# A change to a kernel

A Trainium2 kernel in raw Bass. Each change is traced through the code before it is run; then its result is given, and at the end why.

## The inputs

From the reference program:

~~~python
D_MODEL = 1024
BATCH = 1
SEQ = 256
DEPTH = 1
N_MIXERS = 4
EPS = 1e-6
CONV_WIDTH = 31
HGRN_EXPAND = 128
HGRN_HEADS = D_MODEL // HGRN_EXPAND
HGRN_CHUNK = 64
POOL_WINDOWS = (2, 4, 8, 16)
POOL_GROUPS = len(POOL_WINDOWS)
POOL_DIM = D_MODEL // POOL_GROUPS
SB_HEADS = 16
SB_HEAD_DIM = D_MODEL // SB_HEADS
SB_BLOCK = 128
MOE_GROUPS = 4
MOE_EXPERTS_PER_GROUP = 8
MOE_EXPERTS = MOE_GROUPS * MOE_EXPERTS_PER_GROUP
MOE_TOP_K = 2
MOE_HIDDEN = D_MODEL // 2
MOE_BLOCK = 128
DEPTH_2 = 2
N_A = DEPTH_2 // 2
N_B = DEPTH_2 - N_A
H_A = 16
NOPE_A = 64
ROPE_A = 32
V_A = 64
Q_LORA = 768
KV_LORA = 256
WIDTH_A = H_A * V_A
QBLOCK = 128
H_B = 16
HD_B = 64
WIDTH_B = H_B * HD_B
MOBA_BLOCK = 256
MOBA_TOPK = 3
QCHUNK = 8
THETA = 10000.0
LN_EPS = 1e-5
RMS_EPS = 1e-6
ALPHA = (2 * DEPTH_2) ** 0.25
BETA = (8 * DEPTH_2) ** (-0.25)
_drawn_inputs = setup_inputs
def setup_inputs(seed=0):
    out = dict(first_inputs(seed))
    for name, value in second_inputs(seed + 1).items():
        if name != "x":
            out[name + "_2"] = value
    return out
def setup_inputs(seed=0):
    import zlib
    import numpy as np
    out = dict(_drawn_inputs(seed))
    spreads = {}
    factors = {'ada_b': 3.007,
     'norm_mix_g': 5.403,
     'conv_b_in': 8.0,
     'conv_b_dw': 7.356,
     'conv_ln_g': 4.909,
     'conv_ln_b': 6.692,
     'moe_b_rg': 8.0,
     'moe_b_re': 8.0,
     'mla_q_norm_2': 8.0,
     'mla_kv_norm_2': 8.0}
    for name, (base, spread) in spreads.items():
        noise = np.random.default_rng([zlib.crc32(name.encode()), seed]).standard_normal(out[name].shape)
        drawn = base * np.exp(spread * noise) if base else spread * noise
        out[name] = __import__('jax').numpy.asarray(drawn.astype(out[name].dtype))
    for name, factor in factors.items():
        out[name] = (out[name] * factor).astype(out[name].dtype)
    return out
~~~

## The kernel

This version passes the check below. Parts that the changes do not touch are left out, as marked.

~~~python
from contextlib import ExitStack
import numpy as np
import concourse.bass as bass
from concourse import mybir
ALU = mybir.AluOpType
ACT = mybir.ActivationFunctionType
F32 = mybir.dt.float32
I32 = mybir.dt.int32
AX = mybir.AxisListType
P = 128
T = 256
NT = T // P
D = 1024
KD = D // P
TAPS = 31
EXPERTS = 32
GROUPS = 4
PER_GROUP = EXPERTS // GROUPS
CHOICES = GROUPS + EXPERTS
HIDDEN = 512
KF = HIDDEN // P
SLOTS_A = 2 * T
WIN = 64
PADDED = SLOTS_A + WIN
NOWHERE = SLOTS_A
BIG = 1e30
EPS = 1e-6
LN_EPS = 1e-5
ALPHA = 4 ** 0.25
HEADS = 16
NOPE, ROPE = 64, 32
QK = NOPE + ROPE
HD = 64
KQ = 768 // P
KKV = 256 // P
SCALE_A = QK ** -0.5
SCALE_B = HD ** -0.5
SLOT = 4096
RING = 9
RING_C = 7
BODY = 3
LOOPS = EXPERTS // BODY
PEELED = EXPERTS - LOOPS * BODY
PE_TAPS = (3, 3, 3, 3, 3, 3, 3, 5)
POOL_TAPS = (8, 8, 8, 8, 8, 8, 8, 6)
PRODUCTS = 3
LAST = KD - 1
PE_ORDER = (0, 1, 2, 3, 4, LAST, 5, 6)
DIAGS = 8
SPLIT = 640
PAIRS = HEADS // 2
GATES_AT = 5
GATE_PARTS = (8, 8, 6, 6, 4)
OUT_PARTS = {6: (0, 1), 7: (1, 2), 8: (2, 4), 9: (4, 6)}
C_IDENT, C_ONES = 0, P
TOK_GROUPS = ((0, 4), (4, 7), (7, 8))
R_STRICT, R_IOTA = 0, P
R_IOTA32 = R_IOTA
R_IOTA2 = P + SLOTS_A
R_COLS = 2 * P + SLOTS_A
A_MASK, A_COS, A_SIN = 0, T, 2 * T
A_COLS = 3 * T
B_COLS = 2 * T
VECTORS = [("ada_b", 48), ("conv_b_in", 16), ("norm_mix_g", 8), ("norm_ffn_g", 8), ("final_g", 8),
           ("conv_b_dw", 8), ("conv_ln_g", 8), ("conv_ln_b", 8), ("c", 8), ("mla_q_norm_2", 6),
           ("mla_kv_norm_2", 2), ("ln_g_2", 16), ("ln_b_2", 16), ("conv_w_dw", TAPS * KD)]
COL = {}
# ... lines 68 to 71 left out
PAR = _at
def two_blocks(nc, A, out):
    with ExitStack() as ctx:
        def sb(name, shape, dt=F32):
            return ctx.enter_context(nc.sbuf_tensor(name, shape, dt))
        sems = {}
        def sem(name):
            if name not in sems:
                sems[name] = ctx.enter_context(nc.semaphore(name))
            return sems[name]
        R0 = RING * SLOT
        R = R0 + KD * T
        arena = sb("arena", [P, R + 13312])
        consts = sb("consts", [P, 2 * P])
        par = sb("par", [P, PAR])
        mod = sb("mod", [P, 48])
# ... lines 88 to 90 left out
        ps = [ctx.enter_context(nc.psum_tensor(f"bank{i}", [P, 512], F32)) for i in range(8)]
        def area(off, k, n):
            return arena[:, off:off + k * n].rearrange("p (k n) -> p k n", k=k)
        ident = consts[:, C_IDENT:C_IDENT + P]
        ones = consts[:, C_ONES:C_ONES + P]
        def col(name, j=0):
            return par[:, COL[name] + j:COL[name] + j + 1]
        a1, a2 = der[:, 8:16], der[:, 16:24]
        own = der[:, 28:40].rearrange("p (b q) -> p b q", b=BODY)
        eps6, eps5 = der[:, 24:25], der[:, 25:26]
        xT = area(R0, KD, T)
        sq = area(R + 2048, KD, T)
        h = area(R + 4096, KD, T)
        u = area(R + 6144, KD, TAPS - 1 + T)
        y = area(R + 8432, KD, T)
        sg = area(R + 10480, 4, T)
        diag = area(R, DIAGS, P)
        cact = area(R + 12288, KD, 32)
        ada_rows = arena[:, R + 1024:R + 1536]
        pool_sum = area(R + 1536, 2, T)
        product = area(R + 11504, PRODUCTS, T)
        std = arena[:, R + 6144:R + 6144 + T]
        h2_tok = area(R + 6656, NT, D)
        small = arena[:, R + 9216:R + 10240]
        sel = area(R + 10240, NT, SLOTS_A)
        rc = arena[:, R + 12544:R + 12544 + R_COLS]
        wr = arena[:, R + 8704:R + 8704 + KD * CHOICES].rearrange("p (k n) -> p k n", k=KD)
        logit_rows = small[0:CHOICES, 640:640 + T]
        wr2 = area(R + 6144, KD, CHOICES)
        shift_row, shift_all = small[0:1, 940:940 + CHOICES], small[:, 900:900 + CHOICES]
        squares, square_sums, std_tok, rstd_tok = (small[:, 976:982].rearrange("p (t g) -> p t g", t=NT), small[:, 984:986],
                                                   small[:, 986:988], small[:, 988:990])
        waste = area(R + 2048, NT, D)
        xg = area(R, KD, PADDED)
        xw = [area(R + 4608 + b * KD * WIN, KD, WIN) for b in range(BODY)]
        weighted = [area(R + 12288 + b * NT * P, NT, P) for b in range(BODY)]
        silu_g = arena[0:WIN, R + 8704:R + 8704 + HIDDEN]
        hid = arena[0:WIN, R + 6144:R + 6144 + HIDDEN]
        turned_e = [arena[:, R + 10240 + b * 512:R + 10752 + b * 512] for b in range(BODY)]
# ... lines 130 to 150 left out
        raw_b = area((RING_C + 1) * SLOT, KD, T)
        turned = area((RING_C + 1) * SLOT + 2048, KD, T)
        x_rows = area(R, NT, D)
        affine = area((RING_C + 1) * SLOT, 4, D)
        stats = area(R + 12312, NT, 20)
        def slot(s, k=KD, n=512):
            return arena[:, s * SLOT:s * SLOT + k * n].rearrange("p (k n) -> p k n", k=k)
        use, fills, reads = {}, [0] * 8, [0] * 8
        def plan(name, b, readers=1, counted=1):
            use[name] = (b, fills[b], reads[b], reads[b] + readers)
            fills[b] += counted
            reads[b] += readers
        plan("ms1", 3)
        for i in range(4):
            plan(("ada", i), i % 2)
            plan(("mod", i), 2)
        for j in range(KD):
            plan(("glu_a", j), 2 * (j % 2))
            plan(("glu_g", j), 2 * (j % 2) + 1)
        for j in range(KD):
            plan(("conv", j), 4 + j % 4, counted=0)
        plan("late", 0, counted=0)
        for i, b in ((4, 1), (6, 2), (8, 6)):
            plan(("ada", i), b)
            plan(("mod", i), b)
        plan("mean1", 4, readers=0)
        plan("var1", 5)
        for j in range(KD):
# ... lines 179 to 193 left out
        BEFORE_EXPERTS = list(reads)
# ... lines 195 to 237 left out
        def may_fill(pe, name):
            b, _, before, _ = use[name]
            if before:
                pe.wait_ge(sem(f"bank{b}_read"), before)
            return ps[b]
        def filled(eng, name):
            b, n, _, _ = use[name]
            eng.wait_ge(sem(f"bank{b}_full"), n + 1)
            return ps[b]
        def full(name):
            return sem(f"bank{use[name][0]}_full")
        def read(name):
            return sem(f"bank{use[name][0]}_read")
        def moved(eng, name):
            b, _, _, after = use[name]
            eng.wait_ge(sem(f"bank{b}_read"), after)
        def partly_moved(eng, name, n):
            b, _, before, _ = use[name]
            eng.wait_ge(sem(f"bank{b}_read"), before + n)
        def adds_before(m):
            j = next(c for c in range(KD) if m < sum(POOL_TAPS[:c + 1]))
            return m - j if m > sum(POOL_TAPS[:j]) else m - j + 1
        def adds_through(j):
            return sum(POOL_TAPS[:j + 1]) - (j + 1)
        def rows_of(i):
            return arena[:, R + 4608:R + 5120] if i == 10 else ada_rows
        def whole(s, n=SLOT):
            return arena[:, s * SLOT:s * SLOT + n]
        chunks = []
        def chunk(name, s, parts, last):
            chunks.append((name, s, parts, last))
# ... lines 269 to 278 left out
        CHUNKS_A = len(chunks)
        assert CHUNKS_A % RING == 0
        def next_c():
            return (RING_C - 1 + len(chunks) - CHUNKS_A) % RING_C
# ... lines 283 to 308 left out
        for i, (name, s, parts, _) in enumerate(chunks):
            if i == CHUNKS_A:
                EXPERT_BASE = list(count)
# ... lines 312 to 316 left out
        def arrived(eng, name):
            eng.wait_ge(sem(f"slot{place[name]}"), landed[name])
            return place[name]
# ... lines 320 to 322 left out
        GU_BANK, Y_BANK, T_BANK = ps[0], ps[1], ps[2]
        ACC = ps[4:8]
        C_T = BODY
        expert_w = [A["w_expert_gate"], A["w_expert_up"], A["w_expert_down"]]
        def overflow(eng):
            eng.wait_ge(sem("table_ready"), 1)
            most = eng.value_load(table[0:1, EXPERTS:EXPERTS + 1], min_val=0, max_val=T)
            return most > WIN
        S_P1, S_P2, S_W1, S_W2 = 1000, 1002, 1004, 1006
        block = ctx.enter_context(nc.Block())
        @block.sync
        def _(sp):
            def load(i):
                _, s, parts, _ = chunks[i]
                for dst, src in parts:
                    sp.dma_start(dst, src).then_inc(sem(f"slot{s}"), 16)
            for i in range(CHUNKS_A):
                if i >= RING:
                    filled(sp, chunks[i - RING][3])
                if chunks[i][0] == ("ada", 3):
                    half = SLOT // 2
                    s = chunks[i][1]
                    sp.dma_start(whole(s, half), A["w_ada"][3][:, 0:half]).then_inc(sem("ada_half"), 16)
                    sp.dma_start(arena[:, s * SLOT + half:(s + 1) * SLOT], A["w_ada"][3][:, half:SLOT]) \
                        .then_inc(sem(f"slot{s}"), 16)
                else:
                    load(i)
                if chunks[i][0] == ("ada", 0):
                    sp.dma_start(arena[:, R0:R], A["x_columns"]).then_inc(sem("x_in"), 16)
            def load_matrix(e, b, m):
                s = 3 * b + m
                src = expert_w[m][bass.ds(e, 1)].rearrange("e p n -> p (e n)")
                sp.dma_start(whole(s), src).then_inc(sem(f"slot{s}"), 16)
            for e in range(BODY):
                for m in range(3):
                    filled(sp, chunks[CHUNKS_A - RING + 3 * e + m][3])
                    load_matrix(e, e, m)
            def refill(e, b, freed_gate_up, freed_down):
                sp.wait_ge(gu_full, freed_gate_up)
                load_matrix(e + BODY, b, 0)
                load_matrix(e + BODY, b, 1)
                if freed_down is not None:
                    sp.wait_ge(y_full, freed_down)
                    load_matrix(e + (BODY - 1), (b - 1) % BODY, 2)
            for b in range(BODY):
# ... lines 368 to 371 left out
            for b in range(PEELED):
                e = (LOOPS - 1) * BODY + b
                refill(e, b, e + 1, e)
            sp.wait_ge(y_full, EXPERTS - BODY)
            load_matrix(EXPERTS - 1, PEELED - 1, 2)
            with sp.If(overflow(sp)):
                sp.wait_ge(y_full, EXPERTS)
                with sp.Fori(0, EXPERTS) as e:
                    sp.wait_ge(sem("over_done"), e * 3 + 1)
                    for m in range(3):
                        sp.dma_start(whole(m), expert_w[m][bass.ds(e, 1)].rearrange("e p n -> p (e n)")) \
                            .then_inc(sem("over_in"), 16)
                sp.wait_ge(sem("over_done"), 3 * EXPERTS + 1)
            for i in range(CHUNKS_A, len(chunks)):
                n = i - CHUNKS_A
# ... lines 387 to 389 left out
                elif s == RING_C - 1:
                    sp.wait_ge(gu_full, LOOPS * BODY)
                elif s < 3 * PEELED:
                    e = LOOPS * BODY + s // 3
                    sp.wait_ge(gu_full if s % 3 < 2 else y_full, e + 1)
                load(i)
            sp.wait_ge(sem("turned"), 2 * KD)
            for layer in range(2):
                for at, name in ((0, "ln_g_2"), (1, "ln_b_2")):
                    sp.dma_start(affine[:, 2 * layer + at, :], A[name][layer:layer + 1, :].broadcast_to((P, D))) \
                        .then_inc(sem("affine_in"), 16)
            for t in range(NT):
                for side, lo, hi in (("left", 0, SPLIT), ("right", SPLIT, D)):
                    sp.wait_ge(sem(f"out_{side}"), t + 1)
                    sp.dma_start(out[0, t * P:(t + 1) * P, lo:hi], x_rows[:, t, lo:hi]) \
                        .then_inc(sem("out_done"), 16)
            sp.wait_ge(sem("out_done"), 16 * 2 * NT)
        @block.gpsimd
        def _(pool):
            pool.wait_ge(sem("consts_in"), 16)
            pool.wait_ge(sem("par_in"), 16)
            made, added = 0, 0
            for c in range(KD):
                j = PE_ORDER[c]
                for w in range(PE_TAPS[j]):
                    if made >= DIAGS:
                        pool.wait_ge(sem("diag_used"), made - DIAGS + 1)
                    pool.tensor_scalar(diag[:, made % DIAGS, :], ident, col("conv_w_dw", w * KD + j), 0.0,
                                       ALU.mult, ALU.add).then_inc(sem("diag_ready"), 1)
                    made += 1
                total_ = pool_sum[:, c % 2, :]
                if c >= 2:
                    pool.wait_ge(sem("sums_used"), c - 1)
                for i in range(1, POOL_TAPS[c]):
                    pool.wait_ge(sem("product_ready"), added + i + 1)
                    if i == 1:
                        left = product[:, added % PRODUCTS, :]
                    else:
                        pool.wait_ge(sem("pool_added"), added + i - 1 - c)
                        left = total_
                    pool.tensor_tensor(total_, left, product[:, (added + i) % PRODUCTS, :], ALU.add) \
                        .then_inc(sem("pool_added"), 1)
                added += POOL_TAPS[c]
            pool.wait_ge(sem("diag_used"), made)
            pool.wait_ge(sem("pool_added"), adds_through(LAST))
# ... lines 435 to 474 left out
            def scale_probs(n):
                pool.wait_ge(sem("sum_inverse"), n // 2 + 1)
                b = n % 4
                pool.tensor_scalar(prob[:, b, 0:P], prob[:, b, 0:P], srec[:, b, 0:1], 0.0, ALU.mult, ALU.add)
                pool.tensor_scalar(prob[:, b, P:3 * P], prob[:, b, P:3 * P], srec[:, b, 1:2], 0.0,
                                   ALU.mult, ALU.add).then_inc(sem("probs_ready"), 1)
# ... lines 481 to 500 left out
                scale_probs(HEADS + i)
            for t in range(NT):
                x = x_rows[:, t, SPLIT:D]
                pool.wait_ge(sem("row_inverse"), NT + t + 1)
                pool.tensor_scalar(x, x, stats[:, t, 12:13], stats[:, t, 15:16], ALU.subtract, ALU.mult) \
                    .then_inc(sem("right_step"), 1)
                pool.wait_ge(sem("right_step"), 2 * t + 1)
                pool.tensor_tensor(x, x, affine[:, 2, SPLIT:D], ALU.mult).then_inc(sem("right_step"), 1)
                pool.wait_ge(sem("right_step"), 2 * t + 2)
                pool.tensor_tensor(x, x, affine[:, 3, SPLIT:D], ALU.add).then_inc(sem("out_right"), 1)
        @block.scalar
        def _(act):
            act.dma_start(par[:, :], A["vectors"]).then_inc(sem("par_in"), 16)
            act.dma_start(consts[:, :], A["k_base"]).then_inc(sem("consts_in"), 16)
            act.dma_start(brow[:, :], A["router_bias"]).then_inc(sem("router_in"), 16)
            def norm_std(name, n, eps):
                bank = filled(act, name)
                to = std if name in ("ms1", "var1", "ms2") else std2
                act.activation(to, bank[:, 0:T], ACT.Sqrt, bias=eps, scale=1.0 / n).then_inc(read(name), 1)
            act.wait_ge(sem("par_in"), 16)
            act.activation(cact[:, :, :], par[:, COL["c"]:COL["c"] + 8].unsqueeze(2).broadcast_to((P, KD, 32)),
                           ACT.Silu).then_inc(sem("c_ready"), 1)
            act.wait_ge(sem("x_in"), 16)
            for j in range(KD):
                act.activation(sq[:, j, :], xT[:, j, :], ACT.Square).then_inc(sem("squared0"), 1)
            def ada_row(i, at, n):
                bank = filled(act, ("ada", i))
                act.activation(rows_of(i)[:, at * P:(at + n) * P], bank[:, 0:n * P], ACT.Copy) \
                    .then_inc(read(("ada", i)), 1)
            ada_row(0, 0, 1)
            act.wait_ge(sem("eps_ready"), 2)
            norm_std("ms1", D, eps6)
            for i in (1, 2):
                ada_row(i, i, 1)
            for i in range(4):
                if i == 3:
                    ada_row(3, 3, 1)
                act.wait_ge(sem("a1_ready"), i + 1)
                act.activation(h[:, 2 * i, :], h[:, 2 * i, :], ACT.Identity, bias=mod[:, 2 * i:2 * i + 1],
                               scale=a1[:, 2 * i:2 * i + 1]).then_inc(sem("h_even"), 1)
            def sigmoid(j):
                bank = filled(act, ("glu_g", j))
                if j >= 4:
                    moved(act, ("glu_a", j - 4))
                act.activation(sg[:, j % 4, :], bank[:, 0:T], ACT.Sigmoid, bias=col("conv_b_in", KD + j)) \
                    .then_inc(read(("glu_g", j)), 1)
            def convolved(j):
                act.wait_ge(sem("sums_used"), j + 1)
                bank = ps[use[("conv", j)][0]]
                act.activation(y[:, j, :], bank[:, 0:T], ACT.Copy).then_inc(read(("conv", j)), 1)
            made = [0]
            def products(j, first, last):
                moved(act, ("glu_a", j))
                for i in range(first, min(last, POOL_TAPS[j])):
                    w, m = PE_TAPS[j] + i, made[0]
                    if m >= PRODUCTS:
                        act.wait_ge(sem("pool_added"), adds_before(m - PRODUCTS))
                    act.activation(product[:, m % PRODUCTS, :], u[:, j, w:w + T], ACT.Copy,
                                   scale=col("conv_w_dw", w * KD + j)).then_inc(sem("product_ready"), 1)
                    made[0] += 1
# ... lines 561 to 573 left out
            convolved(6)
            act.wait_ge(sem("sums_used"), KD)
            bank = ps[use["late"][0]]
            act.activation(y[:, LAST, :], bank[:, 0:T], ACT.Copy).then_inc(read("late"), 1)
            for j in range(KD):
                act.wait_ge(sem("centred1"), j + 1)
                act.activation(sq[:, j, :], y[:, j, :], ACT.Square).then_inc(sem("squared1"), 1)
            norm_std("var1", D, eps6)
            for j in range(KD):
# ... lines 583 to 588 left out
            act.dma_start(rc, A["k_route"]).then_inc(sem("route_in"), 16)
            act.dma_start(arena[:, R + 8704:R + 8704 + KD * CHOICES], A["w_router"][0]).then_inc(sem("router_in"), 16)
            def tok_bank(eng, t, g):
                lo, hi = TOK_GROUPS[g]
                bank = filled(eng, ("tok", 1 if g == 2 else t, g))
                at = t * P if g == 2 else 0
                return bank[:, at:at + (hi - lo) * P]
# ... lines 596 to 614 left out
            def gathered(half, j):
                name = ("gather", half, j)
                bank = filled(act, name)
                act.activation(xg[:, j, half * T:(half + 1) * T], bank[:, 0:T], ACT.Identity,
                               bias=mod[:, 24 + j:25 + j], scale=a2[:, j:j + 1]).then_inc(read(name), 1)
            for j in range(0, KD, 2):
                gathered(0, j)
            def silu(full_sem, n, done):
                act.wait_ge(full_sem, n)
                act.activation(silu_g, GU_BANK[WIN:2 * WIN, :], ACT.Silu).then_inc(done, 1)
            def move_turned(full_sem, n, b, done):
                act.wait_ge(full_sem, n)
                act.activation(turned_e[b], T_BANK[:, :], ACT.Copy).then_inc(done, 1)
# ... lines 628 to 648 left out
            act.dma_start(ac, A["k_mla"]).then_inc(sem("mla_in"), 16)
            act.dma_start(arena[:, R + 12352:R + 12352 + KD * ROPE], A["w_rope"][0]).then_inc(sem("wrope_in"), 16)
            norm_std("ms3", D, eps6)
            for j in range(KQ + KKV):
# ... lines 653 to 682 left out
            def attention(layer):
                for n in range(PAIRS + 1):
                    if n == GATES_AT:
                        for half in range(2):
                            name = ("gates", layer, half)
                            bank = filled(act, name)
                            to = gate[:, 4 + 2 * half:6 + 2 * half, :].rearrange("p j n -> p (j n)")
                            act.activation(to, bank[:, :], ACT.Silu).then_inc(read(name), 1)
                    if n < PAIRS:
                        for i in (2 * n, 2 * n + 1):
# ... lines 693 to 706 left out
            def out_norm(layer):
                for t in range(NT):
                    act.wait_ge(sem("moments_ready"), NT * layer + t + 1)
                    act.activation(stats[:, t, 14:15], stats[:, t, 13:14], ACT.Sqrt, bias=eps5) \
                        .then_inc(sem("row_deviation"), 1)
            def turned_back(t):
                name = ("back", t, 0)
                bank = filled(act, name)
                for j in range(KD // 2):
                    act.activation(xT[:, j, t * P:(t + 1) * P], bank[:, j * P:(j + 1) * P], ACT.Identity,
                                   bias=col("ln_b_2", j), scale=col("ln_g_2", j)).then_inc(read(name), 1)
# ... lines 718 to 740 left out
        def _(pe):
            pe.sem_inc(t_full, C_T)
            pe.wait_ge(sem("consts_in"), 16)
            def total(name, src, tiles, ready):
                bank = may_fill(pe, name)
                for k in range(tiles):
                    ready(k)
                    mm = pe.matmul(bank[:, 0:T], ones, src[:, k, :], start=(k == 0), stop=(k == tiles - 1))
                mm.then_inc(full(name), 1)
            def project(name, w, lo, m, rhs, k0=0, n=T, at=0, part=0, tiles=KD, done=True, ready=None):
                bank = ps[use[name][0]]
                for k in range(tiles):
                    if ready:
                        ready(k)
                    mm = pe.matmul(bank[part:part + m, at:at + n], w[:, k, lo:lo + m], rhs[:, k0 + k, :],
                                   start=(k == 0), stop=(k == tiles - 1))
                if done:
                    mm.then_inc(full(name), 1)
            def ada(first, n):
                pe.wait_ge(sem("c_ready"), 1)
                bank = may_fill(pe, ("ada", first))
                for i in range(n):
                    if first == 3:
                        pe.wait_ge(sem("ada_half"), 16)
                        w = slot(place["ada", 3])
                    else:
                        w = slot(arrived(pe, ("ada", first + i)))
                    for k in range(KD):
                        if first == 3 and k == KD // 2:
                            arrived(pe, ("ada", 3))
                        for c in range(4):
                            mm = pe.matmul(bank[32 * c:32 * c + 32, i * P:(i + 1) * P], cact[:, k, :],
                                           w[:, k, c * P:(c + 1) * P], start=(k == 0), stop=(k == KD - 1),
                                           skip_group_check=True)
                mm.then_inc(full(("ada", first)), 1)
            def ada_columns(first, at, n, to):
                bank = may_fill(pe, ("mod", first))
                moved(pe, ("ada", first))
                for i in range(n):
                    mm = pe.transpose(bank[:, to + i * P:to + (i + 1) * P],
                                      rows_of(first)[:, (at + i) * P:(at + i + 1) * P], ident)
                mm.then_inc(full(("mod", first)), 1)
            for b in range(4, 8):
                pe.matmul(ps[b][:, 0:T], ones, consts[:, 0:T], start=True, stop=True).then_inc(sem("primed"), 1)
            ada(0, 1)
            total("ms1", sq, KD, lambda k: pe.wait_ge(sem("squared0"), k + 1))
            ada(1, 1)
            ada_columns(0, 0, 1, 0)
            ada(2, 1)
            ada_columns(1, 1, 1, 0)
            ada_columns(2, 2, 1, 0)
            ada(3, 1)
            ada_columns(3, 3, 1, 0)
            def glu(j):
                w = slot(arrived(pe, ("glu", j // 2)))
                may_fill(pe, ("glu_a", j))
                project(("glu_a", j), w, (j % 2) * P, P, h,
                        ready=(lambda k: pe.wait_ge(sem("h_odd" if k % 2 else "h_even"), k // 2 + 1))
                        if j == 0 else None)
                may_fill(pe, ("glu_g", j))
                project(("glu_g", j), w, 256 + (j % 2) * P, P, h)
            made = [0]
            def convolve(j):
# ... lines 804 to 806 left out
                else:
                    to = ps[use[("conv", j)][0]][:, 0:T]
                    pe.wait_ge(sem("chain_odd" if j % 2 else "chain_even"), j // 2 + 1)
                pe.wait_ge(sem("u_edge"), 1)
                moved(pe, ("glu_a", j))
                for w in range(n):
                    pe.wait_ge(sem("diag_ready"), made[0] + 1)
                    mm = pe.matmul(to, diag[:, made[0] % DIAGS, :], u[:, j, w:w + T],
                                   start=(j == LAST and w == 0), stop=False, skip_group_check=True)
                    mm.then_inc(sem("diag_used"), 1)
                    made[0] += 1
                if j < LAST:
                    add_sum(j)
            def add_sum(j):
                to = ps[use["late" if j == LAST else ("conv", j)][0]][:, 0:T]
                pe.wait_ge(sem("pool_added"), adds_through(j))
                pe.matmul(to, ident, pool_sum[:, j % 2, :], start=False, stop=True, skip_group_check=True) \
                    .then_inc(sem("sums_used"), 1)
            for j in range(4):
                glu(j)
            for j in range(4):
                convolve(j)
                glu(4 + j)
            mean = use["mean1"][0]
            def add_to_mean(first, last):
                for k in range(first, last):
                    moved(pe, ("conv", k))
                    if k == 0:
                        may_fill(pe, "mean1")
                    mm = pe.matmul(ps[mean][:, 0:T], ones, y[:, k, :], start=(k == 0), stop=(k == KD - 1))
                if last == KD:
                    mm.then_inc(full("mean1"), 1)
# ... lines 839 to 849 left out
            add_to_mean(6, KD)
            total("var1", sq, KD, lambda k: pe.wait_ge(sem("squared1"), k + 1))
            ada(8, 2)
            def proj1(j):
                w = slot(arrived(pe, ("proj1", j // 4)))
                may_fill(pe, ("proj1", j))
                project(("proj1", j), w, (j % 4) * P, P, h,
                        ready=(lambda k: pe.wait_ge(sem("act_ready"), k + 1)) if j == 0 else None)
            def token_major(g):
                lo, hi = TOK_GROUPS[g]
                for t in range(NT):
                    bank = may_fill(pe, ("tok", t, g)) if g < 2 or t == 0 else ps[use["tok", t, g][0]]
                    at = t * P if g == 2 else 0
                    for j in range(lo, hi):
                        moved(pe, ("proj1", j))
                        mm = pe.transpose(bank[:, at + (j - lo) * P:at + (j - lo + 1) * P], xT[:, j, t * P:(t + 1) * P],
                                          ident)
                    if g < 2 or t == 1:
                        mm.then_inc(full(("tok", t, g)), 1)
            def logits(first, last):
                bank = may_fill(pe, "logit_rows") if first == 0 else ps[use["logit_rows"][0]]
                pe.wait_ge(sem("wr2_ready"), 1)
                for k in range(first, last):
                    moved(pe, ("proj1", k))
                    mm = pe.matmul(bank[0:CHOICES, 0:T], wr2[:, k, :], xT[:, k, :], start=(k == 0), stop=(k == KD - 1))
                if last == KD:
                    mm.then_inc(full("logit_rows"), 1)
# ... lines 877 to 890 left out
            moved(pe, "shift_row")
            pe.matmul(bank[:, 0:CHOICES], ones[0:1, :], shift_row, start=True, stop=True).then_inc(full("shift_all"), 1)
            logits(0, 4)
            proj1(7)
# ... lines 895 to 914 left out
            pe.matmul(bank[:, 64:96], ones, picked[:, 0, :], start=True, stop=False)
            pe.matmul(bank[:, 64:96], ones, picked[:, 1, :], start=False, stop=True).then_inc(full("rank"), 1)
            def gather(half):
                for j in range(KD):
                    name = ("gather", half, j)
                    bank = may_fill(pe, name)
                    for t in range(NT):
                        pe.wait_ge(sem("sel_ready"), t + 1)
                        mm = pe.matmul(bank[:, 0:T], h2_tok[:, t, j * P:(j + 1) * P],
                                       sel[:, t, half * T:(half + 1) * T], start=(t == 0), stop=(t == NT - 1))
                    mm.then_inc(full(name), 1)
# ... lines 926 to 928 left out
            def gate_up(b, wu, wg):
                for k in range(KD):
                    for half, w in ((0, wu), (1, wg)):
                        mm = pe.matmul(GU_BANK[half * WIN:(half + 1) * WIN, :], xw[b][:, k, :], w[:, k, :],
                                       start=(k == 0), stop=(k == KD - 1), skip_group_check=True)
                return mm
            def turn(b):
                for t in range(NT):
                    lo = KF * WIN + t * P
                    pe.transpose(T_BANK[:, lo:lo + P], weighted[b][:, t, :], ident)
                for f in range(KF):
                    mm = pe.transpose(T_BANK[:, f * WIN:(f + 1) * WIN], hid[:, f * P:(f + 1) * P],
                                      ident[0:WIN, 0:WIN])
                return mm
            def down(b, w):
                for f in range(KF):
                    for half in range(2):
                        mm = pe.matmul(Y_BANK[half * WIN:(half + 1) * WIN, :], hid_t[b][:, f, :],
                                       w[:, f, half * 512:(half + 1) * 512], start=(f == 0), stop=(f == KF - 1),
                                       skip_group_check=True)
                return mm
            def combine(b, first=False):
                for j in range(4):
                    for half in range(2):
                        rows_ = slice(half * WIN, (half + 1) * WIN)
                        mm = pe.matmul(ACC[2 * half + j // 2][:, (j % 2) * T:(j % 2 + 1) * T],
                                       y_e[rows_, j * P:(j + 1) * P], comb[b][rows_, :],
                                       start=(first and j % 2 == 0), stop=False, skip_group_check=True)
                return mm
            def begin(e, b, uses, first=False):
                pe.wait_ge(win_ready, e + 1)
                pe.wait_ge(sem(f"slot{3 * b}"), uses(3 * b, 0))
                pe.wait_ge(sem(f"slot{3 * b + 1}"), uses(3 * b + 1, 0))
                if not first:
                    pe.wait_ge(hid_ready, e)
                gate_up(b, slot(3 * b + 1), slot(3 * b)).then_inc(gu_full, 1)
            def finish(e, b, uses, second=False, third=False):
                b1, b2 = (b - 1) % BODY, (b - 2) % BODY
                pe.wait_ge(hid_ready, e)
                turn(b1).then_inc(t_full, 1)
                if not second:
                    pe.wait_ge(y_moved, e - 1)
                    combine(b2, first=third)
                pe.wait_ge(sem(f"slot{3 * b1 + 2}"), uses(3 * b1 + 2, -1 if b == 0 else 0))
                pe.wait_ge(t_moved, e)
                down(b1, slot(3 * b1 + 2, KF, D)).then_inc(y_full, 1)
            def last_uses(s, back):
                return (LOOPS + 1 + back) * 16 + EXPERT_BASE[s]
# ... lines 977 to 997 left out
            with pe.If(more):
                with pe.Fori(0, EXPERTS) as e:
                    pe.wait_ge(sem("over_in"), e * 48 + 48)
                    for r in range(3):
# ... lines 1002 to 1009 left out
                        combine(0).then_inc(sem("over_done"), 1)
            total("ms3", sq2, KD, lambda k: pe.wait_ge(sem("squared3"), k + 1))
            for n in range(2):
                w = slot(arrived(pe, ("cq", n)))
                for j in range(4 * n, 4 * n + 4):
                    may_fill(pe, ("cq", j))
                    project(("cq", j), w, (j % 4) * P, P, xT,
                            ready=(lambda k: pe.wait_ge(sem("x_normed"), k + 1)) if j == 0 else None)
            total("msq", sq2, KQ, lambda k: pe.wait_ge(sem("squared5"), k + 1))
            bank = may_fill(pe, "mskv")
            for k in range(KKV):
# ... lines 1021 to 1041 left out
            def pairs(name, w, heads, lo, rhs, k0, tiles):
                bank = may_fill(pe, name)
                for c in range(2):
                    for k in range(tiles):
                        for half in range(2):
                            mm = pe.matmul(bank[half * NOPE:(half + 1) * NOPE, c * T:(c + 1) * T],
                                           w[:, k, heads + 2 * c + half, lo:lo + NOPE], rhs[:, k0 + k, :],
                                           start=(k == 0), stop=(k == tiles - 1), skip_group_check=True)
                mm.then_inc(full(name), 1)
# ... lines 1051 to 1062 left out
            def more_gates(layer, w, lo, n):
                for i in range(lo, lo + n):
                    tile, k = divmod(i, KD)
                    name = ("gates", layer, tile // 2)
                    bank = may_fill(pe, name) if i % (2 * KD) == 0 else ps[use[name][0]]
                    mm = pe.matmul(bank[:, (tile % 2) * T:(tile % 2 + 1) * T], w[:, k, tile * P:(tile + 1) * P],
                                   xT[:, k, :], start=(k == 0), stop=(k == KD - 1), skip_group_check=True)
                    if i % (2 * KD) == 2 * KD - 1:
                        mm.then_inc(full(name), 1)
            def out_part(layer, t, halves, ws, first, last):
                for half in halves:
                    name = ("out", layer, t, half)
                    bank = may_fill(pe, name) if first == 0 else ps[use[name][0]]
                    for k in range(first, last):
                        if t == 0 and half == 0:
                            moved(pe, ("o", layer, k))
                        mm = pe.matmul(bank[:, :], o[:, k, t * P:(t + 1) * P], ws[half][:, k, :],
                                       start=(k == 0), stop=(k == KD - 1), skip_group_check=True)
                    if last == KD:
                        mm.then_inc(full(name), 1)
            def attention(layer, q_of, k_of, ready, w):
                ws = [slot(place["wo", layer, half]) for half in range(2)]
                for n in range(PAIRS + 2):
                    if n < PAIRS:
# ... lines 1087 to 1092 left out
                        for c in range(2):
                            pe.matmul(banks[c][:, P:3 * P], q_of(2 * n + c)[:, P:T], k_of(2 * n + c)[:, 0:T],
                                      start=True, stop=True).then_inc(full(names[c]), 1)
                    if n < len(GATE_PARTS):
                        more_gates(layer, w, sum(GATE_PARTS[:n]), GATE_PARTS[n])
# ... lines 1098 to 1132 left out
            def out_layer(layer):
                ws = [slot(place["wo", layer, half]) for half in range(2)]
                out_part(layer, 0, range(2), ws, OUT_PARTS[max(OUT_PARTS)][1], KD)
                for half in range(2):
                    out_part(layer, 1, (half,), ws, 0, KD)
                    if layer == 0:
                        turn_back(half)
            def turn_back(t):
                pe.wait_ge(sem("row_normed"), t + 1)
                for half in range(2):
                    name = ("back", t, half)
                    bank = may_fill(pe, name)
                    for j in range(4):
                        mm = pe.transpose(bank[:, j * P:(j + 1) * P],
                                          x_rows[:, t, (4 * half + j) * P:(4 * half + j + 1) * P], ident)
                    mm.then_inc(full(name), 1)
            def ready_a(n):
                if n == 0:
                    pe.wait_ge(sem("krope_spread"), 1)
                    for g in range(HEADS // 4):
                        moved(pe, ("kn", g))
                    pe.wait_ge(sem("mla_in"), 16)
                    for t in range(NT):
                        for n in range(2):
                            moved(pe, ("v1", t, n))
                moved(pe, ("qn", n // 2))
                pe.wait_ge(sem("q_ready"), n // 2 + 1)
# ... lines 1160 to 1162 left out
            def layer_ready(k):
                for t in range(NT):
                    partly_moved(pe, ("back", t, k // 4), k % 4 + 1)
# ... lines 1166 to 1187 left out
            def ready_b(n):
                if n == 0:
                    for t in range(NT):
                        for n in range(2):
                            moved(pe, ("v2", t, n))
                pe.wait_ge(sem("turned"), KD + n + 1)
# ... lines 1194 to 1198 left out
        def _(dve):
            steps = [0]
            def then(ins):
                steps[0] += 1
                ins.then_inc(sem("vector_step"), 1)
                dve.wait_ge(sem("vector_step"), steps[0])
            rstd_count = [0]
            def inverse(name, parked):
                moved(dve, name)
                dve.reciprocal(parked, std if name in ("ms1", "var1", "ms2") else std2) \
                    .then_inc(sem("rstd_ready"), 1)
                rstd_count[0] += 1
                dve.wait_ge(sem("rstd_ready"), rstd_count[0])
                return parked
            def rstd_of(name):
                return inverse(name, ps[use[name][0]][:, T:2 * T])
            dve.memset(eps6, EPS).then_inc(sem("eps_ready"), 1)
            dve.memset(eps5, LN_EPS).then_inc(sem("eps_ready"), 1)
            rstd = rstd_of("ms1")
            dve.memset(u[:, :, 0:TAPS - 1], 0.0).then_inc(sem("u_edge"), 1)
            dve.wait_ge(sem("par_in"), 16)
            dve.wait_ge(sem("x_in"), 16)
            for j in range(KD):
                dve.tensor_tensor(h[:, j, :], xT[:, j, :], rstd, ALU.mult).then_inc(sem("x_scaled"), 1)
            def by_side(a, i):
                return a[:, 0:16].rearrange("p (s j) -> p s j", s=2)[:, :, 2 * i:2 * i + 2]
            for i in range(4):
                bank = filled(dve, ("mod", i))
                dve.tensor_tensor(by_side(mod, i),
                                  bank[:, 0:P].rearrange("p (s j n) -> p s j n", s=2, j=2)[:, :, :, 0],
                                  by_side(par, i), ALU.add).then_inc(read(("mod", i)), 1)
                moved(dve, ("mod", i))
                at = slice(2 * i, 2 * i + 2)
                dve.scalar_tensor_tensor(out=a1[:, at], in0=mod[:, 8 + 2 * i:10 + 2 * i], scalar=1.0,
                                         in1=par[:, COL["norm_mix_g"] + 2 * i:COL["norm_mix_g"] + 2 * i + 2],
                                         op0=ALU.add, op1=ALU.mult).then_inc(sem("a1_ready"), 1)
                dve.wait_ge(sem("a1_ready"), i + 1)
# ... lines 1236 to 1239 left out
            def modulation(i):
                bank = filled(dve, ("mod", i))
                dve.tensor_tensor(mod[:, 4 * i:4 * i + 8],
                                  bank[:, 2 * P:4 * P].rearrange("p (c n) -> p c n", c=8)[:, :, 0],
                                  par[:, 4 * i:4 * i + 8], ALU.add).then_inc(read(("mod", i)), 1)
                moved(dve, ("mod", i))
            def merge_glu(j):
                bank = filled(dve, ("glu_a", j))
                moved(dve, ("glu_g", j))
                dve.scalar_tensor_tensor(out=u[:, j, TAPS - 1:], in0=bank[:, 0:T], scalar=col("conv_b_in", j),
                                         in1=sg[:, j % 4, :], op0=ALU.add, op1=ALU.mult) \
                    .then_inc(read(("glu_a", j)), 1)
# ... lines 1252 to 1271 left out
            FIRST_TAPS = 10
            dve.wait_ge(sem("u_edge"), 1)
            for j in range(KD + 1):
                if j < KD:
# ... lines 1276 to 1317 left out
            def tmp(at, n, e):
                return small[:, at:at + n * e].rearrange("p (t e) -> p t e", t=n)
            def wide(a, n):
                return a.unsqueeze(2).broadcast_to((P, NT, n))
# ... lines 1322 to 1429 left out
            def gathered(half, j):
                name = ("gather", half, j)
                bank = filled(dve, name)
                dve.tensor_scalar(xg[:, j, half * T:(half + 1) * T], bank[:, 0:T], a2[:, j:j + 1],
                                  mod[:, 24 + j:25 + j], ALU.mult, ALU.add).then_inc(read(name), 1)
            for j in range(1, KD, 2):
                gathered(0, j)
            def gated(done):
                dve.tensor_tensor(hid, GU_BANK[0:WIN, :], silu_g, ALU.mult).then_inc(done, 1)
            def move_result(done):
                dve.tensor_copy(y_e, Y_BANK[:, :]).then_inc(done, 1)
# ... lines 1441 to 1553 left out
            def merge(layer, p):
                name = ("o", layer, p)
                bank = filled(dve, name)
                moved(dve, ("gate", layer, p) if p < 4 else ("gates", layer, (p - 4) // 2))
                dve.tensor_tensor(o[:, p, :], bank[:, 0:T], gate[:, p, :], ALU.mult).then_inc(read(name), 1)
# ... lines 1559 to 1618 left out
def tiles(w, n):
    k = w.shape[0] // P
    return w.reshape(k, P, w.shape[1] // n, n).transpose(2, 1, 0, 3).reshape(-1, P, k * n)
def laid_out(a):
    vectors = [a[name].reshape(-1, P).T for name, _ in VECTORS]
    glu = a["conv_w_in"][0].reshape(D, 2, 4, 256).transpose(0, 2, 1, 3).reshape(D, 2 * D)
    ada = a["ada_w"][0]
    sides = ada[:, 0:2 * D].reshape(D, 2, 4, 2 * P).transpose(0, 2, 1, 3).reshape(D, 2 * D)
    ada = np.concatenate([sides, ada[:, 2 * D:]], 1)
    mla = a["mla_w_in_2"][0]
    out = {
        "x_columns": tiles(a["x"][0].T, T)[0],
# ... lines 1631 to 1653 left out
def shape_constants():
# ... lines 1655 to 1660 left out
    def tables(dim):
        inv = np.float32(10000.0) ** (-np.arange(0, dim, 2, dtype=np.float32) / np.float32(dim))
        ang = np.arange(T, dtype=np.float32)[None, :] * inv.astype(np.float32)[:, None]
        ang = np.concatenate([ang, ang], 0)
        return np.cos(ang), np.sin(ang)
# ... lines 1666 to 1669 left out
    mla[:, A_COS:A_COS + T] = np.tile(cos, (P // ROPE, 1))
    mla[:, A_SIN:A_SIN + T] = np.tile(sin * sign, (P // ROPE, 1))
    cos, sin = tables(HD)
    away = np.where(np.arange(HD) < HD // 2, 1.0, -1.0)[:, None]
    moba = np.concatenate([np.tile(cos, (2, 1)), np.tile(sin * away, (2, 1))], 1)
    return {"k_base": base, "k_route": route, "k_mla": mla, "k_moba": moba}
def kernel(**inputs):
# ... lines 1677 to 1679 left out
    arrays, A = {}, {}
# ... lines 1681 to 1683 left out
    for name, a in given.items():
        arrays[f"in_{name}"] = a
        A[name] = nc.dram_tensor(f"in_{name}", a.shape, mybir.dt.from_np(a.dtype), kind="ExternalInput").ap()
    out = nc.dram_tensor("out_0", (1, T, D), F32, kind="ExternalOutput").ap()
# ... lines 1688 to 1691 left out
~~~

## The check

Each version is built for the chip and then run in the instruction-level simulator with its race detector on. The run must end, and the outputs must be finite and agree with the reference within bounds. A version can fail by a data race, a semaphore race, a deadlock, NaN or inf, wrong values, a read of memory that it has not written, or a refusal by the build. The simulator fills memory that was never written with NaN and refuses most reads of bytes that still belong to an earlier tile.

## Change 1, to the kernel above

~~~diff
--- before.py
+++ after.py
@@ -44,6 +44,7 @@
 PE_TAPS = (3, 3, 3, 3, 3, 3, 3, 5)
 POOL_TAPS = (8, 8, 8, 8, 8, 8, 8, 6)
 PRODUCTS = 3
+SUMS = 3
 LAST = KD - 1
 PE_ORDER = (0, 1, 2, 3, 4, LAST, 5, 6)
 DIAGS = 8
@@ -107,7 +108,7 @@
         diag = area(R, DIAGS, P)
         cact = area(R + 12288, KD, 32)
         ada_rows = arena[:, R + 1024:R + 1536]
-        pool_sum = area(R + 1536, 2, T)
+        pool_sum = area(R + 12544, SUMS, T)
         product = area(R + 11504, PRODUCTS, T)
         std = arena[:, R + 6144:R + 6144 + T]
         h2_tok = area(R + 6656, NT, D)
@@ -163,7 +164,7 @@
         plan("ms1", 3)
         for i in range(4):
             plan(("ada", i), i % 2)
-            plan(("mod", i), 2)
+            plan(("mod", i), 2 + i % 2)
         for j in range(KD):
             plan(("glu_a", j), 2 * (j % 2))
             plan(("glu_g", j), 2 * (j % 2) + 1)
@@ -336,6 +337,9 @@
                 _, s, parts, _ = chunks[i]
                 for dst, src in parts:
                     sp.dma_start(dst, src).then_inc(sem(f"slot{s}"), 16)
+            sp.dma_start(par[:, :], A["vectors"]).then_inc(sem("par_in"), 16)
+            sp.dma_start(consts[:, :], A["k_base"]).then_inc(sem("consts_in"), 16)
+            sp.dma_start(arena[:, R0:R], A["x_columns"]).then_inc(sem("x_in"), 16)
             for i in range(CHUNKS_A):
                 if i >= RING:
                     filled(sp, chunks[i - RING][3])
@@ -347,8 +351,6 @@
                         .then_inc(sem(f"slot{s}"), 16)
                 else:
                     load(i)
-                if chunks[i][0] == ("ada", 0):
-                    sp.dma_start(arena[:, R0:R], A["x_columns"]).then_inc(sem("x_in"), 16)
             def load_matrix(e, b, m):
                 s = 3 * b + m
                 src = expert_w[m][bass.ds(e, 1)].rearrange("e p n -> p (e n)")
@@ -417,9 +419,9 @@
                     pool.tensor_scalar(diag[:, made % DIAGS, :], ident, col("conv_w_dw", w * KD + j), 0.0,
                                        ALU.mult, ALU.add).then_inc(sem("diag_ready"), 1)
                     made += 1
-                total_ = pool_sum[:, c % 2, :]
-                if c >= 2:
-                    pool.wait_ge(sem("sums_used"), c - 1)
+                total_ = pool_sum[:, c % SUMS, :]
+                if c >= SUMS:
+                    pool.wait_ge(sem("sums_used"), c - SUMS + 1)
                 for i in range(1, POOL_TAPS[c]):
                     pool.wait_ge(sem("product_ready"), added + i + 1)
                     if i == 1:
@@ -510,8 +512,6 @@
                 pool.tensor_tensor(x, x, affine[:, 3, SPLIT:D], ALU.add).then_inc(sem("out_right"), 1)
         @block.scalar
         def _(act):
-            act.dma_start(par[:, :], A["vectors"]).then_inc(sem("par_in"), 16)
-            act.dma_start(consts[:, :], A["k_base"]).then_inc(sem("consts_in"), 16)
             act.dma_start(brow[:, :], A["router_bias"]).then_inc(sem("router_in"), 16)
             def norm_std(name, n, eps):
                 bank = filled(act, name)
@@ -527,10 +527,9 @@
                 bank = filled(act, ("ada", i))
                 act.activation(rows_of(i)[:, at * P:(at + n) * P], bank[:, 0:n * P], ACT.Copy) \
                     .then_inc(read(("ada", i)), 1)
-            ada_row(0, 0, 1)
             act.wait_ge(sem("eps_ready"), 2)
             norm_std("ms1", D, eps6)
-            for i in (1, 2):
+            for i in range(3):
                 ada_row(i, i, 1)
             for i in range(4):
                 if i == 3:
@@ -782,12 +781,12 @@
                 mm.then_inc(full(("mod", first)), 1)
             for b in range(4, 8):
                 pe.matmul(ps[b][:, 0:T], ones, consts[:, 0:T], start=True, stop=True).then_inc(sem("primed"), 1)
+            total("ms1", sq, KD, lambda k: pe.wait_ge(sem("squared0"), k + 1))
             ada(0, 1)
-            total("ms1", sq, KD, lambda k: pe.wait_ge(sem("squared0"), k + 1))
+            ada_columns(0, 0, 1, 0)
             ada(1, 1)
-            ada_columns(0, 0, 1, 0)
+            ada_columns(1, 1, 1, 0)
             ada(2, 1)
-            ada_columns(1, 1, 1, 0)
             ada_columns(2, 2, 1, 0)
             ada(3, 1)
             ada_columns(3, 3, 1, 0)
@@ -820,7 +819,7 @@
             def add_sum(j):
                 to = ps[use["late" if j == LAST else ("conv", j)][0]][:, 0:T]
                 pe.wait_ge(sem("pool_added"), adds_through(j))
-                pe.matmul(to, ident, pool_sum[:, j % 2, :], start=False, stop=True, skip_group_check=True) \
+                pe.matmul(to, ident, pool_sum[:, j % SUMS, :], start=False, stop=True, skip_group_check=True) \
                     .then_inc(sem("sums_used"), 1)
             for j in range(4):
                 glu(j)
@@ -1214,8 +1213,8 @@
                 return inverse(name, ps[use[name][0]][:, T:2 * T])
             dve.memset(eps6, EPS).then_inc(sem("eps_ready"), 1)
             dve.memset(eps5, LN_EPS).then_inc(sem("eps_ready"), 1)
+            dve.memset(u[:, :, 0:TAPS - 1], 0.0).then_inc(sem("u_edge"), 1)
             rstd = rstd_of("ms1")
-            dve.memset(u[:, :, 0:TAPS - 1], 0.0).then_inc(sem("u_edge"), 1)
             dve.wait_ge(sem("par_in"), 16)
             dve.wait_ge(sem("x_in"), 16)
             for j in range(KD):
~~~

### Trace

1. Hunks in order.
 - `SUMS = 3` is added.
 - `pool_sum` moves from R+1536 (2 × 256 columns) to R+12544 (3 × 256 columns).
 - `("mod", i)` moves from bank 2 to banks 2, 3, 2, 3.
 - The loads of `par`, `consts` and `x_columns` go to the head of the sync queue (`par_in`, `consts_in`, `x_in`). The x load after `("ada", 0)` and the two scalar-queue loads go away.
 - Pool uses `c % SUMS` and waits `sums_used` >= c-2 from c = 3.
 - Scalar: `ada_row(0, 0, 1)` now follows `norm_std("ms1")`.
 - PE: `total("ms1")` comes before `ada(0, 1)`, and each `ada_columns` follows its own `ada`.
 - `add_sum` reads `pool_sum[:, j % SUMS, :]`.
 - Vector: the memset of `u[:, :, 0:TAPS - 1]` (`u_edge`) moves ahead of `rstd_of("ms1")`.

2. Space for `pool_sum`: 12544 + 3·256 = 13312, exactly the arena's end at R+13312. `cact` is R+12288 to R+12288+8·32 = R+12544, so it touches without overlap. `product` ends at 11504+768 = 12272. `rc` begins at R+12544 and has R_COLS = 256+512 = 768 columns, so it is the same bytes. Can the `rc` load land on sums still being read? The scalar queue runs `act.wait_ge(sem("sums_used"), KD)` before the late copy, and `act.dma_start(rc, ...)` is later on that queue. All eight reading matmuls have completed by then, and they waited on the adds. Ordered.

3. Rotation of the sums. c = 0, 1, 2 write slots 0, 1, 2 with no wait. c = 3 writes slot 0 after `sums_used` >= 1, which is `add_sum(0)`. c = 5 writes slot 2 after 3, and c = 7 writes slot 1 after 5, when sum 4 (4 % 3 = 1) has been used. The reader for j = 7 takes 7 % 3 = 1, the same slot. The scalar queue treats `sums_used` j+1 as sum j, and that numbering is unchanged. The wait is weaker than before, so it adds no cycle.

4. Start-up loads. `par_in`, `consts_in` and `x_in` each still get one increment of 16, now from sync. Consumers wait 16: PE on `consts_in`, Pool on both constants, scalar on `par_in` then `x_in`, vector on `par_in` and `x_in`. The destinations have no earlier user in the printed lines. Each semaphore has one DMA in flight, so no count is mixed.

5. Could the new PE and scalar orders deadlock? PE needs `squared0` 1 to 8 for `ms1`; scalar makes them after `x_in` with no wait on PE. Then scalar does `norm_std("ms1")`, rows 0, 1, 2; PE does ada0, columns 0, ada1, columns 1, ada2, columns 2, ada3. `ada(2)` waits for bank 0 to be read once, which `ada_row(0)` supplies. `ada_columns(2)` waits for vector's read of mod 0; vector reaches it after `ms1` and the eight products. Scalar blocks at `a1_ready` 1 only after row 2. `ada_row(3)` follows three modulations, and mod 0 to 2 are filled by PE before `ada(3)`. No cycle.

6. Fill order against the plan. Bank 3 is planned ms1, mod 1, mod 3, then `glu_g` 1; PE issues them so. Bank 2 is mod 0, mod 2, then `glu_a` 1. Counts agree: mod 1 has before = 1, mod 3 has before = 2.

7. What else lives in bank 3? `rstd_of` returns `ps[use[name][0]][:, T:2 * T]`, so the inverse of `ms1` is parked in bank 3, columns 256 to 511. Vector writes it with `reciprocal` and reads it in eight `tensor_tensor(h[:, j, :], xT[:, j, :], rstd, ...)`. PE's mod 1 transpose writes bank 3, columns 0 to 127, after `may_fill` (bank3_read >= 1, given by scalar's `norm_std`) and `moved(pe, ("ada", 1))` (scalar's row 1). Neither comes from vector. No byte is shared, but bank and partitions are.

8. Is anything else holding that transpose back? The slot arrival of ada 1 is a DMA, and `c_ready` is scalar. Mod 0 is read by vector after the eight products, but its reader count is on bank 2 and is not waited for before mod 1. So PE's write and vector's accesses to bank 3 are unordered. The Trainium skill's page on PSUM says two engines on one bank and quadrant at once collide even at disjoint columns, and asks for guards per bank. Whether they coincide in time depends on the ada 1 load of 2 MiB, queued behind x and ada 0, which probably arrives after the products. Possible, not certain. Mod 3 waits for mod 1's read and is ordered.

9. The moved memset. `u = area(R + 6144, KD, TAPS - 1 + T)`, so `u[:, 0, 0:30]` is R+6144 to R+6173. `std = arena[:, R + 6144:R + 6144 + T]` is R+6144 to R+6399. The first 30 columns are the same bytes. Before the change, `rstd_of("ms1")` came first: it waits for scalar's write of `std`, reads it by `reciprocal`, waits `rstd_ready`, and only then zeroes the edge.

10. After the change vector issues the `eps6` memset, the `eps5` memset, the `u` memset (`u_edge`), then `rstd_of("ms1")`. Scalar's writer is `act.activation(to, bank[:, 0:T], ACT.Sqrt, ...)` with `to = std`. What precedes it: `par_in`, `x_in`, `eps_ready` >= 2 and bank 3 full. The `eps_ready` count comes from the two memsets ahead of the `u` memset and does not cover it; PE's `ms1` fill rests on `squared0` alone. `u_edge` is awaited by PE's convolve and by vector before the taps, both much later. So two engines write R+6144 to R+6173 with nothing ordering them.

11. Effect on values. Scalar needs the x load and eight squares, so its write normally lands after the memset. The 30 left-edge columns of channel tile 0 then hold standard deviations, not zeros. `merge_glu(0)` writes only `u[:, 0, TAPS - 1:]`, so it does not clear them. The convolution's first outputs of tile 0 read them through `u[:, 0, w:w + T]` and come out finite and wrong. In the opposite order the reciprocal of a zeroed `std` would give inf. Either way the zeroed edge and `std` cannot both survive.

12. Weighing. The `std`/`u` overlap is a write-write pair without a semaphore on every schedule, met at the very start, ahead of any output comparison. The wrong values follow from the same pair and would appear only at the end. The bank 3 sharing is a second fault of the same class. `pool_sum`, the loads and the queue orders hold. The forecast is that the race detector reports a data race first, most likely scalar's `std` write against vector's memset of the edge of `u`, with wrong values as the runner-up.

Verdict before the run: it fails with a data race (chance of passing: 3 in 100).

### Result

The version failed with a data race.

~~~text
RaceCondition: Single-core race (core 0)
WRITE(arena) without proper synchronization with prior op WRITE(arena) which is DVE instruction #3, but this WRITE is only synchronized with DVE instructions through #2.
Prior Instruction I-4513 : DVE Memset out=[dt.float32@arena_set+45056:[[52224, 128], [286, 8], [1, 30]]] mode=Const constant=0  update:S[u_edge]++1
Current Instruction I-978 : ACT Activation wait:S[bank3_full]>=1 out=[dt.float32@arena_set+45056:[[52224, 128], [1, 256]]] in=[dt.float32@bank3_set:[[512, 128], [1, 256]], dt.float32@der_set+24:[[40, 128], [1, 1]], 0.0009765625, 0] func=ActivationFunctionType.Sqrt  update:S[bank3_read]++1
~~~

## Trying a fix

Steps 9 and 10 found this: DVE #3, the `u_edge` memset, and scalar's Sqrt both write from `arena` column 45056 = R+6144, and scalar knows DVE only through #2, the `eps5` memset. Step 7's unguarded bank 3 needs `x_scaled` >= 8 before mod 1's transpose.

~~~diff
--- before.py
+++ after.py
@@ -786,4 +786,5 @@
             ada_columns(0, 0, 1, 0)
             ada(1, 1)
+            pe.wait_ge(sem("x_scaled"), KD)
             ada_columns(1, 1, 1, 0)
             ada(2, 1)
@@ -1214,6 +1215,6 @@
             dve.memset(eps6, EPS).then_inc(sem("eps_ready"), 1)
             dve.memset(eps5, LN_EPS).then_inc(sem("eps_ready"), 1)
+            rstd = rstd_of("ms1")
             dve.memset(u[:, :, 0:TAPS - 1], 0.0).then_inc(sem("u_edge"), 1)
-            rstd = rstd_of("ms1")
             dve.wait_ge(sem("par_in"), 16)
             dve.wait_ge(sem("x_in"), 16)
~~~

The memset again follows the reciprocal and `rstd_ready`, so `std` is written and read before its bytes become the edge. The new PE wait counts the eight products, which need only `ms1`, `par_in` and `x_in`, all independent of mod 1, so no cycle forms. The rotation, loads and bank counts were traced as sound. The remaining risk is a left-out user of R+12544 onwards during the convolution, or a left-out `x_scaled` increment. A pass is likely. Chance of passing: 88 in 100.

The patched version passed the check.

The pass confirms the restored memset order and shows no deadlock from the new wait; the patched version was not run on a chip. The edit on the vector queue cures the reported fault and takes back the change's early memset. The added wait on the PE queue orders bank 3, giving up overlap of mod 1's transpose with the eight products; no run tested it alone. Giving `std` columns of its own could have kept the early memset, if free columns were found.

## Why change 1 failed

The rule is from the code and the message: two engines writing the same bytes need a semaphore between them, and it must cover the write itself.

In the original kernel `rstd_of("ms1")` ran first. Its `moved` waited for scalar's `Sqrt`, and its `rstd_ready` wait covered the reciprocal's read before the memset.

A chip would be harmed too (not run). If `std` lands last, the convolution's zero edge holds deviations. If the memset lands between `Sqrt` and reciprocal, zeros are inverted.

The trace in hindsight. The forecast was right. Steps 9 and 10 decided it.

Step 10 is false in "PE's `ms1` fill rests on `squared0` alone": PE also waits for `consts_in` 16 first. Neither comes from the vector engine, so the finding stands.

Step 8's bank 3 fault was not reported. The patched version does not have it, since PE waits for all eight products before mod 1's transpose. Step 8's timing estimate was a guess, and no run shows a collision. The pass keeps the three sums and the new queue orders apart from the memset's place and that added wait. It bears out steps 3 and 5 for the simulator, step 5 with the wait included.

To carry over. When an initialising write moves ahead of a wait, list every buffer whose address range overlaps it and check that each read or write there by another engine is ordered with it by semaphore waits, directly or through other engines, which cover that very instruction and not only the ones before it.
